# A change to a kernel

A Trainium2 kernel in raw Bass. Each change is traced through the code before it is run; then its result is given, and at the end why.

## The inputs

From the reference program:

~~~python
D_MODEL = 1024
BATCH = 1
SEQ = 512
DEPTH = 1
HG_HEADS = 8
HG_HEAD_DIM = 128
HG_WIDTH = HG_HEADS * HG_HEAD_DIM
HG_CHUNK = 64
LRU_WIDTH = D_MODEL
LRU_HEADS = 8
LRU_HEAD_DIM = LRU_WIDTH // LRU_HEADS
LRU_CONV = 4
LRU_C = 8.0
CONV_WIDTH = D_MODEL
CONV_KERNEL = 31
N_BRANCH = 3
D_FF = 2816
MIX_COLS = (4 * HG_WIDTH) + (2 * LRU_WIDTH) + (2 * CONV_WIDTH) + (N_BRANCH * D_MODEL)
_first_inputs = first_inputs
_narrow_inputs = first_inputs
GRID_W = 64
CTX_LEN = 256
A_HEADS = 8
A_HEAD_DIM = 64
D_A = A_HEADS * A_HEAD_DIM
LORA_W = 64
LORA_A = 64
LORA_G = 128
B_HEADS = 8
B_HEAD_DIM = 64
D_B = B_HEADS * B_HEAD_DIM
WIN_H = 8
WIN_W = 16
N_EXPERTS = 16
N_GROUPS = 4
EXPERTS_PER_GROUP = N_EXPERTS // N_GROUPS
TOP_K = 2
D_EXPERT = 512
RMS_EPS = 1e-6
GN_EPS = 64e-5
IN_SPLITS = (D_A, D_A, D_A, 2 * LORA_W, 2 * LORA_A, LORA_G, D_B, D_B, D_B, D_MODEL, D_MODEL)
IN_COLS = sum(IN_SPLITS)
IN_OFFSETS = tuple(int(o) for o in np.cumsum(IN_SPLITS)[:-1])
def setup_inputs(seed=0):
    out = dict(first_inputs(seed))
    for name, value in second_inputs(seed + 1).items():
        if name != "x":
            out[name + "_2"] = value
    return out
def setup_inputs(seed=0):
    import zlib
    import numpy as np
    out = dict(_drawn_inputs(seed))
    spreads = {}
    factors = {'cv_dw_b': 3.132,
     'cv_ln_g': 4.837,
     'cv_ln_b': 4.827,
     'ctx_2': 8.0,
     'c_ctx_2': 8.0,
     'mod_b_2': 8.0,
     'norm1_g_2': 8.0,
     'norm2_g_2': 37.686,
     'rw_w0_2': 43.512,
     'rw_w_lora_b_2': 64.0,
     'rw_a0_2': 64.0,
     'rw_a_lora_b_2': 64.0,
     'rw_k_k_2': 64.0,
     'rw_k_a_2': 64.0,
     'rw_r_k_2': 3.138,
     'rw_ln_g_2': 64.0,
     'rw_ln_b_2': 64.0,
     'na_q_g_2': 8.0,
     'na_k_g_2': 8.0,
     'na_rpb_2': 8.0,
     'proj_b_2': 7.306,
     'router_bias_2': 8.0}
    for name, (base, spread) in spreads.items():
        noise = np.random.default_rng([zlib.crc32(name.encode()), seed]).standard_normal(out[name].shape)
        drawn = base * np.exp(spread * noise) if base else spread * noise
        out[name] = jnp.asarray(drawn.astype(out[name].dtype))
    for name, factor in factors.items():
        out[name] = (out[name] * factor).astype(out[name].dtype)
    return out
~~~

## The kernel

This version passes the check below. Parts that the changes do not touch are left out, as marked.

~~~python
from contextlib import ExitStack
import numpy as np
import concourse.bass as bass
from concourse import mybir
ALU = mybir.AluOpType
ACT = mybir.ActivationFunctionType
AX = mybir.AxisListType
F32 = mybir.dt.float32
U32 = mybir.dt.uint32
F32R = mybir.dt.float32r
P = 128
T = 512
TC = 256
TA = T + TC
D = 1024
DT = D // P
FF = 2816
FT = FF // P
HEADS = 8
SLAB = 8
RING = 4
E = 16
DE = 512
NB = 23
SLOTS = NB * P
LEVELS = (64, 32, 16, 8, 4, 2, 1)
CONV = 31
PAR = [
    ("norm_ffn1", DT), ("norm_mix", DT), ("norm_ffn2", DT), ("norm_final", DT), ("norm1", DT), ("norm2", DT),
# ... lines 30 to 36 stand in the diff
for _n, _c in PAR:
    PAR_AT[_n] = _at
    _at += _c
# ... lines 40 to 46 stand in the diff
for _n, _c in PARTS:
    SLAB_AT[_n] = _at
    _at += _c
N_SLABS = _at
SPLIT_AT = {}
_at = 0
for _n, _c in PARTS:
    if _n in ("ffn1_in", "ffn1_out", "hv0", "hq0", "hv1", "hgrn", "lru", "ffn2_in", "ffn2_out", "merge", "mix_out", "in2", "v2", "gates", "proj", "out2"):
        SPLIT_AT[_n] = _at
        _at += _c
class Steps:
    def __init__(self, sem, names, base=0):
        self.sem, self.names, self.base = sem, names.split(), base
        assert len(set(self.names)) == len(self.names)
    def at(self, unit, name):
        return unit * len(self.names) + (self.base + self.names.index(name) + 1)
    def end(self, units):
        return self.base + units * len(self.names)
class Order:
    def __init__(self, sem, marks):
        self.sem = sem
        self.value = {mark: n + 1 for n, mark in enumerate(marks)}
        assert len(self.value) == len(marks)
    def at(self, name, unit):
# ... lines 71 to 77 stand in the diff
            return ctx.enter_context(nc.sbuf_tensor(name, shape, dt))
        def sem(name):
            return ctx.enter_context(nc.semaphore(name))
        place = {}
        def both_types(name, shape):
            at = (nc.sbuf_base + 31) // 32 * 32
            plain = sb(name, shape)
            place[name] = at
            return plain, nc.alloc_sbuf_tensor_at(name + "_r", shape, F32R, offset=at)
        ring, ring_r = both_types("ring", [P, RING, SLAB, P])
        resid, resid_r = both_types("resid", [P, DT, T])
        xn, xn_r = both_types("xn", [P, DT, T])
        pv = sb("pv", [P, NPAR])
        negpv = sb("negpv", [P, 1])
        ones = sb("ones", [P, P])
        ident = sb("ident", [P, P])
# ... lines 94 to 99 left out
        std = sb("std", [P, T])
        scr = sb("scr", [P, 32])
        mem_at = (nc.sbuf_base + 31) // 32 * 32
        mem = sb("mem", [P, 69 * T])
        def part_of_mem(name, first, shape, dt=F32R):
# ... lines 105 to 119 left out
        psum = ctx.enter_context(nc.psum_tensor("psum", [P, 8, T], F32))
        def col(name, i=0, n=1):
            a = PAR_AT[name]
            return pv[:, a + i:a + i + n] if isinstance(i, int) else pv[:, bass.ds(i + a, n)]
        slab_in = [sem(f"slab_in{r}") for r in range(RING)]
        slab_used = sem("slab_used")
        x_in = sem("x_in")
# ... lines 127 to 130 left out
        sq_ready = sem("sq_ready")
# ... lines 132 to 134 left out
        xn_ready = sem("xn_ready")
        resid_ready = sem("resid_ready")
# ... lines 137 to 145 left out
        hid_ready = sem("hid_ready")
# ... lines 147 to 151 left out
        def use_slab(pe, part, j, i=0, per=0):
            s, v = slab(part, j, i, per)
            pe.wait_ge(slab_in[s], v)
            return ring[:, s, :, :]
        def f(ap):
            return ap.bitcast(F32)
        def split_hi(act, part, j, i=0, per=0):
            w = use_slab(act, part, j, i, per)
            act.activation(WHI.get(part, whi)[:, (SLAB_AT[part] + j) % RING, :, :], w, ACT.Copy).then_inc(w_hi, 1)
# ... lines 161 to 173 left out
        def x_hi_act(act, norms, xh):
            for j in range(DT):
                act.wait_ge(xn_ready, DT * norms + j + 1)
                act.activation(xh[:, j, :], xn[:, j, :], ACT.Copy).then_inc(x_hi, 1)
        def x_lo_tile(dve, name, xh, j):
            dve.wait_ge(x_hi, INPUT_AT[name] + j + 1)
            dve.tensor_tensor(xn_r[:, j, :], xn[:, j, :], f(xh[:, j, :]), ALU.subtract).then_inc(x_lo, 1)
        def start_pool(pool):
            pool.memset(ones[:, :], 1.0).then_inc(const_ready, 1)
            pool.memset(ident[:, :], 0.0).then_inc(const_ready, 1)
# ... lines 184 to 210 left out
        def start_sync(sp):
            sp.dma_start(pv[:, :], par).then_inc(par_in, 16)
            sp.dma_start(resid[:, :, :], x_t).then_inc(x_in, 16)
        def stream_sync(sp):
            for r in range(RING):
                sp.dma_start(ring[:, r, :, :], stream[r]).then_inc(slab_in[r], 16)
            last = N_SLABS // RING * RING
            with sp.Fori(1, last // RING) as i:
                for r in range(RING):
                    sp.wait_ge(slab_used, i * RING + (r + 1 - RING))
                    sp.dma_start(ring[:, r, :, :], stream[i * RING + r]).then_inc(slab_in[r], 16)
            for g in range(last, N_SLABS):
                sp.wait_ge(slab_used, g + 1 - RING)
                sp.dma_start(ring[:, g % RING, :, :], stream[g]).then_inc(slab_in[g % RING], 16)
# ... lines 225 to 232 left out
        def start_dve(dve):
# ... lines 234 to 241 left out
            step(dve.reciprocal(lb[:, 1, :], lb[:, 0, :]).then_inc(v.sem, 1), "smx")
# ... lines 243 to 251 left out
            step(dve.reciprocal(scr[:, 24:32], scr[:, 0:8]).then_inc(v.sem, 1), "sp0")
# ... lines 253 to 259 left out
        def root(act, n):
            act.preload_act_table_set("natural_log_exp_and_others")
            act.wait_ge(sum_ready, n + 1)
            act.activation(std[:, :], psum[:, NORM_BANK[n], :], ACT.Ln, bias=eps[:, 0:1], scale=1.0 / D).then_inc(std_ready, 1)
            act.wait_ge(std_ready, n + 1)
            act.activation(std[:, :], std[:, :], ACT.Exp, scale=-0.5).then_inc(rstd_ready, 1)
        def norm_act(act, n, updates, ready=None, before=None):
            if not updates:
                act.wait_ge(x_in, 16)
                act.wait_ge(const_ready, N_CONST)
            for j in range(DT):
                if before is not None:
                    before(j)
                if updates:
                    act.wait_ge(ready or resid_ready, updates - DT + j + 1)
                act.activation(xn[:, j, :], resid[:, j, :], ACT.Square).then_inc(sq_ready, 1)
            root(act, n)
        def norm_sum(pe, n, j):
            pe.wait_ge(sq_ready, DT * n + j + 1)
            ins = pe.matmul(psum[:, NORM_BANK[n], :], ones[:, :], xn[:, j, :], start=j == 0, stop=j == DT - 1)
# ... lines 280 to 286 left out
        def norm_dve(dve, n, gain, target, xh=None, name=None):
            dve.wait_ge(rstd_ready, n + 1)
            for j in range(DT):
                dve.scalar_tensor_tensor(target[:, j, :], resid[:, j, :], col(gain, j), std[:, :],
                                         ALU.mult, ALU.mult).then_inc(xn_ready, 1)
                if xh is not None and j >= 2:
                    x_lo_tile(dve, name, xh, j - 2)
# ... lines 294 to 299 stand in the diff
            with pe.Fori(0, FT // 2) as i:
                for half in range(2):
                    pe.wait_ge(hid_ready, 2 * i + (base + half + 1))
                    for b in range(2):
                        w = use_split(pe, part, 2 * half + b, i, 4)
                        for k in range(DT):
                            if half == 0 and b == 0:
                                pe.wait_ge(x_lo, INPUT_AT[f"ffn{n + 1}"] + k + 1)
                            ins = product(pe, psum[:, 2 * half + b, :], w, k, ffn_xh[:, k, :], xn_r[:, k, :],
                                          k == 0, k == DT - 1)
                        ins.then_inc(slab_used, 1)
            part = f"ffn{n + 1}_out"
            def out_slab(k, j, i, per, start, stop):
# ... lines 313 to 315 left out
                ins.then_inc(slab_used, 1)
            pe.wait_ge(hid_ready, 2 + base + FT)
# ... lines 318 to 324 left out
            for m in range(DT):
                for k in (FT - 2, FT - 1):
                    w = use_split(pe, part, k)
                    ins = product(pe, psum[:, m, :], w, m, hid_hi[:, k, :], hid_lo[:, k, :], False, k == FT - 1)
                    if m == DT - 1:
                        ins.then_inc(slab_used, 1)
# ... lines 331 to 336 left out
        def ffn_act(act, n):
            base = n * FT
            part = f"ffn{n + 1}_in"
            split_hi(act, part, 0)
            split_hi(act, part, 1)
            x_hi_act(act, 2 * n, ffn_xh)
            with act.Fori(0, FT // 2) as i:
                for half in range(2):
                    split_hi(act, part, 2 * half + 2, i, 4)
                    split_hi(act, part, 2 * half + 3, i, 4)
                    act.wait_ge(slab_used, i * 4 + (SLAB_AT[part] + 2 * half + 2))
                    act.wait_ge(hid_ready, 2 * i + (base + half + 1))
# ... lines 349 to 357 stand in the diff
                for j in range(4):
                    split_lo(pool, part, j, i, 4)
            for j in range(3 * FT // 4 * 4, 3 * FT):
                split_lo(pool, part, j)
        def ffn_dve(dve, n):
            base = n * FT
            with dve.Fori(0, FT // 2) as i:
                for half in range(2):
                    dve.wait_ge(sig_ready, 2 * i + (base + half + 1))
                    dve.tensor_tensor(gu[:, half, :], gu[:, half, :], psum[:, 2 * half, :], ALU.mult).then_inc(sg_ready, 1)
                    dve.wait_ge(sg_ready, 2 * i + (base + half + 1))
                    dve.tensor_tensor(gu[:, half, :], gu[:, half, :], psum[:, 2 * half + 1, :], ALU.mult).then_inc(hraw_ready, 1)
# ... lines 370 to 375 stand in the diff
                else:
                    dve.wait_ge(slab_used, SLAB_AT[f"ffn{n + 1}_out"] + FT)
                dve.scalar_tensor_tensor(resid[:, m, :], psum[:, m, :], 0.5, resid[:, m, :],
                                         ALU.mult, ALU.add).then_inc(resid_ready, 1)
# ... lines 380 to 386 left out
        hval = mem[:, 8 * T:16 * T].rearrange("p (c d) -> p c d", c=4)
# ... lines 388 to 408 left out
        def hgrn_pool(pool):
            pool.dma_start(vb, vbias).then_inc(vb_in, 16)
            pool.memset(zero_row[:, :], 0.0).then_inc(zero_ready, 1)
            pool.wait_ge(zero_ready, 1)
            pool.dma_start(xs_dram.rearrange("(b p) d -> p b d", p=P),
                           zero_row[:, :].unsqueeze(1).to_broadcast([P, NB + 1, D])).then_inc(xs_zeroed, 16)
            pool.wait_ge(resid_ready, DT)
            for j in range(3):
                split_lo(pool, "hq0", j)
            pool.dma_start(spill, resid[:, :, :]).then_inc(mix_spilled, 16)
# ... lines 419 to 428 left out
        def hgrn_product(pe, bank, h, n):
# ... lines 430 to 434 left out
            ins.then_inc(slab_used, 1)
# ... lines 436 to 444 left out
        def hgrn_values(pe, g):
            for s in range(4):
# ... lines 447 to 458 left out
                ins.then_inc(slab_used, 1)
        def proj_done(eng, h, n):
            part, j = head_slab(h, n - 1)
            eng.wait_ge(slab_used, SLAB_AT[part] + j + 1)
# ... lines 463 to 523 left out
        def hgrn_act(act):
# ... lines 525 to 527 left out
            def query(h, count):
                proj_done(act, h, 1)
                act.wait_ge(hi.sem, hi.at(h - 1, "s7"))
                act.activation(hq, psum[:, 0, :], ACT.Sigmoid, bias=b(0, h)).then_inc(s, count)
            def gate(h, count):
                proj_done(act, h, 2)
                act.wait_ge(hv.sem, hv.at(h - 2, "y2"))
                act.activation(hgl[h % 2], psum[:, 1, :], ACT.Sigmoid, bias=b(3, h)).then_inc(s, count)
# ... lines 536 to 543 left out
            def head(h):
# ... lines 545 to 563 left out
                act.activation(hkdT, psum[:, 4, :], ACT.Copy).then_inc(s, 3 if last else 1)
# ... lines 565 to 576 left out
                act.activation(ho, psum[:, 4, :], ACT.Square).then_inc(s, 2 if last else 1)
# ... lines 578 to 829 left out
        def ln_root_act(act):
            s = ln_act.sem
            act.wait_ge(ln_pe.sem, ln_pe.at(0, "var"))
            act.activation(std[:, :], psum[:, 7, :], ACT.Ln, bias=eps[:, 1:2], scale=1.0 / D).then_inc(s, 1)
            act.wait_ge(s, ln_act.at(0, "lnv"))
            act.activation(std[:, :], std[:, :], ACT.Exp, scale=-0.5).then_inc(s, 1)
            for j in range(DT):
                act.wait_ge(ln_dve.sem, ln_dve.at(0, f"n{j}"))
                act.activation(lnsq[:, j, :], y_cv[:, j, :], ACT.Sigmoid, bias=col("cv_ln_b", j)).then_inc(s, 1)
        def lru_dve(dve):
# ... lines 840 to 844 left out
            def channels(j, last):
# ... lines 846 to 855 left out
                dve.wait_ge(la.sem, la.at(j, "sb"))
# ... lines 857 to 883 left out
                dve.wait_ge(la.sem, la.at(j, "mult"))
# ... lines 885 to 892 left out
        def late_taps(dve, first, n):
            for i in range(first, first + n):
                t, j = EARLY + i // DT, i % DT
                if i < DT:
                    dve.wait_ge(lv.sem, lv.end(DT))
# ... lines 898 to 901 left out
        def ln_centre_dve(dve):
            s = ln_dve.sem
            dve.wait_ge(ln_pe.sem, ln_pe.at(0, "mu"))
            dve.tensor_scalar(mu, psum[:, 6, :], 1.0 / D, None, ALU.mult).then_inc(s, 1)
# ... lines 906 to 923 left out
        def merge_pe(pe):
            for n in range(STEPS):
# ... lines 926 to 944 left out
                ins.then_inc(slab_used, 1)
# ... lines 946 to 950 left out
                ins.then_inc(slab_used, 1)
            for m in range(DT):
                pe.wait_ge(resid_ready, DT + m - 1)
# ... lines 954 to 958 left out
                ins.then_inc(slab_used, 1)
# ... lines 960 to 963 left out
        def merge_act(act):
# ... lines 965 to 969 left out
            def high(m):
                act.wait_ge(sum_dve, DT + m + 1)
                act.activation(mrg_hi[:, m, :], merged[:, m, :], ACT.Copy).then_inc(x_hi, 1)
            for n in range(STEPS):
                b, m = divmod(n, DT)
                act.wait_ge(slab_used, SLAB_AT["merge"] + 2 * n + 1)
                if n >= 2:
                    act.wait_ge(gated_dve, n - 1)
                act.activation(gt[:, n % 2, :], psum[:, 2 * (n % 3), :], ACT.Sigmoid,
                               bias=col("b_mix", (8 + b) * DT + m)).then_inc(gate_act, 1)
                next_slab(2 * n + 4)
                next_slab(2 * n + 5)
                if b == 0 and m >= 4:
                    if m == 4:
                        act.wait_ge(lv.sem, lv.end(DT))
                    for k in (2 * m - 8, 2 * m - 7):
                        act.activation(y_hi[1][:, k, :], y_lru[:, k, :], ACT.Copy).then_inc(y_hi_act, 1)
# ... lines 987 to 989 left out
                if n in (LN_STEP + 1, LN_STEP + 2):
                    for k in range(4 * (n - LN_STEP - 1), 4 * (n - LN_STEP)):
                        act.wait_ge(ln_dve.sem, ln_dve.at(0, f"y{k}"))
                        act.activation(y_hi[2][:, k, :], y_cv[:, k, :], ACT.Copy).then_inc(y_hi_act, 1)
# ... lines 994 to 996 left out
        def merge_dve(dve):
# ... lines 998 to 1003 left out
            for n in range(STEPS):
                b, m = divmod(n, DT)
                dve.wait_ge(slab_used, SLAB_AT["merge"] + 2 * n + 2)
# ... lines 1007 to 1031 left out
            for m in range(DT):
                dve.wait_ge(slab_used, SLAB_AT["mix_out"] + m + 1)
                dve.tensor_tensor(resid[:, m, :], psum[:, 6 + m % 2, :], resid[:, m, :], ALU.add).then_inc(resid_ready, 1)
        Z = mem[:, 0:23 * TA].rearrange("p (n t) -> p n t", t=TA)
        vB = mem[:, 17664:17664 + 6 * T].rearrange("p (n c) -> p n c", c=T)
        hc = mem[:, 20736:20736 + DT * TC].rearrange("p (k t) -> p k t", t=TC)
        N0 = 22784
        sqc = mem[:, N0:N0 + DT * TC].rearrange("p (k t) -> p k t", t=TC)
        stdc = mem[:, N0 + DT * TC:N0 + DT * TC + TC]
        yb = mem[:, N0:N0 + 4 * T].rearrange("p (k t) -> p k t", t=T)
# ... lines 1042 to 1055 stand in the diff
        cn_pe = sem("ctxnorm_pe")
        cn_dve = sem("ctxnorm_dve")
        in2_act = sem("in2_act")
        in2_dve = sem("in2_dve")
        v2_act = sem("v2_act")
        v2_dve = sem("v2_dve")
        spilled = sem("spilled")
# ... lines 1063 to 1118 stand in the diff
            def shifted(j):
                dve.wait_ge(mid, DT * (n - 4) + j + 1)
                dve.tensor_scalar(xn[:, j, :], xn[:, j, :], shift(j), None, ALU.add).then_inc(xn_ready, 1)
            def low(j):
                if n == 4:
                    dve.wait_ge(x_hi, INPUT_AT["in2"] + j + 1)
                    dve.tensor_tensor(xn_r[:, j, :], xn[:, j, :], f(xh2[:, j, :]), ALU.subtract).then_inc(x_lo, 1)
# ... lines 1126 to 1134 left out
        def rstd_dve(dve, n):
            dve.wait_ge(rstd_ready, n + 1)
        def block2_pool(pool):
            pool.wait_ge(resid_ready, 3 * DT)
            pool.dma_start(shared[:, 0:11 * P], masks).then_inc(mask_in, 16)
            pool.dma_start(hc, ctx_t).then_inc(ctx_in, 16)
            pool.wait_ge(xn_ready, 4 * DT)
            pool.dma_start(spill, resid[:, :, :]).then_inc(spilled, 16)
# ... lines 1143 to 1153 left out
        qk_act = Order(sem("qk_act"), [("sq", 0), ("sq", 1), ("root", 0), ("sq", 2), ("root", 1), ("sq", 3), ("root", 2),
# ... lines 1155 to 1158 left out
        def qk_sum(pe, n):
# ... lines 1160 to 1162 left out
            else:
                pe.wait_ge(qk_act.sem, qk_act.at("root", n - 1))
# ... lines 1165 to 1169 left out
        def qk_square(act, n):
# ... lines 1171 to 1179 left out
            act.activation(qk_scratch(n), src, ACT.Square).then_inc(qk_act.sem, 1)
# ... lines 1181 to 1188 left out
        def qk_norm(dve, n):
            rstd = qk_scratch(n)
            dve.wait_ge(qk_act.sem, qk_act.at("root", n))
            dve.reciprocal(rstd, rstd).then_inc(qk_dve.sem, 1)
            dve.wait_ge(qk_dve.sem, qk_dve.at("inv", n))
            z = Z[:, NORMED[n], 0:T] if n < 4 else Z[:, NORMED[n], :]
            dve.scalar_tensor_tensor(z, z, col("q_g") if n < 4 else col("k_g"), rstd, ALU.mult, ALU.mult).then_inc(qk_dve.sem, 1)
        def block2_pe(pe):
            for t in range(23):
# ... lines 1198 to 1212 left out
                ins.then_inc(slab_used, 1)
# ... lines 1214 to 1217 left out
            for s in range(4):
# ... lines 1219 to 1229 left out
                ins.then_inc(slab_used, 1)
# ... lines 1231 to 1234 left out
        def block2_act(act):
            split_hi(act, "in2", 0)
            split_hi(act, "in2", 1)
            for j in range(DT):
                act.wait_ge(xn_ready, 4 * DT + j + 1)
                act.activation(xh2[:, j, :], xn[:, j, :], ACT.Copy).then_inc(x_hi, 1)
            split_hi(act, "in2", 2)
            split_hi(act, "in2", 3)
            for j in range(DT):
                act.wait_ge(cn_dve, 2 + DT + j)
                act.activation(hch[:, j, :], hc[:, j, :], ACT.Copy).then_inc(x_hi, 1)
            for t in range(23):
                act.wait_ge(slab_used, SLAB_AT["in2"] + t + 1)
                act.activation(Z[:, IN2[t], 0:T], psum[:, t % 2, :], ACT.Copy).then_inc(in2_act, 1)
                if t + 4 < 23:
                    split_hi(act, "in2", t + 4)
                else:
                    split_hi(act, "v2", t + 4 - 23)
# ... lines 1253 to 1258 left out
            for n in range(3):
                split_hi(act, "gates", n)
            act.wait_ge(slab_used, SLAB_AT["v2"] + 4)
            for tt in range(3):
                act.activation(vB[:, tt, :], psum[:, tt, :], ACT.Copy).then_inc(v2_act, 1)
            na_act(act)
            rwkv_act(act)
# ... lines 1266 to 1283 stand in the diff
            for j in range(DT):
                dve.wait_ge(cn_dve, 2 + j)
                dve.tensor_scalar(hc[:, j, :], hc[:, j, :], modv[:, j, 1:2], None, ALU.add).then_inc(cn_dve, 1)
            for j in range(DT):
                dve.wait_ge(x_hi, INPUT_AT["ctx"] + j + 1)
                dve.tensor_tensor(hcl[:, j, :], hc[:, j, :], f(hch[:, j, :]), ALU.subtract).then_inc(x_lo, 1)
            for t in range(23):
                if IN2[t] in BOTH:
                    u = t - 4
                    dve.wait_ge(slab_used, SLAB_AT["in2"] + t + 1)
# ... lines 1294 to 1296 left out
            dve.wait_ge(slab_used, SLAB_AT["v2"] + 4)
# ... lines 1298 to 1326 left out
        def na_pool(pool):
            def biases(p):
# ... lines 1329 to 1333 left out
                for hh in range(2):
                    pool.dma_start(rb[p % 2][:, hh, :, :], rpb[2 * p + hh].rearrange("p (j c) -> p j c", j=16)).then_inc(rb_in, 16)
# ... lines 1336 to 1339 left out
            def store(n):
                pool.wait_ge(gate_tanh, n + 1)
                pool.dma_start(gates_dram[:, n, :], tanh_sb[n % 2]).then_inc(gate_stored[n % 2], 16)
# ... lines 1343 to 1356 left out
        def na_pe(pe):
            def scores(g):
                p, hh, qt = pair(g), head(g), rows(g)
                r = slice(64 * hh, 64 * hh + 64)
                if g == 0:
                    pe.wait_ge(qk_dve.sem, qk_dve.end())
# ... lines 1363 to 1380 left out
            def values(g):
# ... lines 1382 to 1385 left out
                first = pair(g) * P + 64 * head(g)
# ... lines 1387 to 1395 left out
            def gate(g, part):
                n, first = g // 2, 4 * (g % 2) + 2 * part
# ... lines 1398 to 1402 left out
                if first == DT - 2:
                    ins.then_inc(slab_used, 1)
# ... lines 1405 to 1416 left out
        def na_act(act):
            def probs(g):
                u = g % 8
                act.wait_ge(na_d.sem, na_d.at("n", g))
                act.activation(sc[:, g % 2, :], sc[:, g % 2, :], ACT.Exp, bias=stat[:, 1, u:u + 1],
                               accum_out=stat[:, 2, u:u + 1]).then_inc(na_a.sem, 1)
            def out(p):
                act.wait_ge(na_p.sem, na_p.at("y", p))
                act.activation(yb[:, p, :], psum[:, 4, :], ACT.Copy).then_inc(na_a.sem, 1)
            def gate(n):
                act.wait_ge(slab_used, SLAB_AT["gates"] + n + 1)
# ... lines 1428 to 1431 left out
            for g in range(UNITS):
                act.wait_ge(na_p.sem, na_p.at("t", g))
                act.activation(pT[:, g % 2, 0:T], psum[:, 4, :], ACT.Copy).then_inc(na_a.sem, 1)
# ... lines 1435 to 1443 left out
        def na_dve(dve):
# ... lines 1445 to 1467 left out
            for g in range(UNITS):
# ... lines 1469 to 1472 left out
                dve.reciprocal(stat[:, 3, u:u + 1], stat[:, 2, u:u + 1]).then_inc(s, 1)
# ... lines 1474 to 1479 left out
        L = 64
        W8 = 8 * L
        regions = {"a": [15 * TA, N0], "b": [N0 + 4 * T, 69 * T]}
        def take(n, where):
            lo, hi_ = regions[where]
            assert lo + n <= hi_, (where, n)
            regions[where][0] += n
            return mem[:, lo:lo + n]
# ... lines 1488 to 1521 left out
        class Marks:
# ... lines 1523 to 1528 left out
            def at(self, c, n):
                return self.value[c, n]
            def end(self):
# ... lines 1532 to 1692 left out
        def rwkv_pe(pe):
# ... lines 1694 to 1708 left out
            def tiles(n, bank, *terms, start=None, at=None):
                first = n * L if at is None else at
# ... lines 1711 to 1910 left out
        def rwkv_dve(dve):
# ... lines 1912 to 1946 left out
            def cumulate(c, d):
# ... lines 1948 to 1951 left out
                cs, sw = csb[:, 4 * L * d:4 * L * (d + 1)], sgb[d][:, 0:4 * L]
# ... lines 1953 to 1990 left out
            def level_x(c, l):
                for d in range(2):
                    wait(pe_l, c, f"W{l}{d}")
                    wait(dve_m, c, "X") if l == 1 else wait(dve_l, c, f"x{l - 1}{d}")
                    first = 4 * L if l == 5 else 0
# ... lines 1996 to 2152 left out
            dve.wait_ge(xa.sem, xa.at(0, "std"))
# ... lines 2154 to 2520 left out
        def moe_act(act):
# ... lines 2522 to 2533 left out
            def h_high(b):
                act.wait_ge(hT_done, b + 1)
                act.activation(hh[:, :, :], psum[:, 2, :].rearrange("p (k t) -> p k t", t=P), ACT.Copy).then_inc(hh_done, 1)
            def store(b, used):
# ... lines 2538 to 2540 left out
                for n in range(2):
                    act.activation(y_t[:, n * T:(n + 1) * T], psum[:, 5 + n, :], ACT.Copy).then_inc(y_out, 1)
                act.wait_ge(y_out, b * 2 + 2)
                act.dma_start(ys_dram[bass.ds(b * P, P), :], y_t[:, :]).then_inc(y_st, 16)
            x_high(0, 0)
            act.wait_ge(e_used, 4)
            act.activation(sig_t[:, :], psum[:, 0, :], ACT.Sigmoid).then_inc(sig_done, 1)
            x_high(1, 1)
            hi_part(act, 0, 1)
            def block(b, odd):
# ... lines 2551 to 2555 left out
                act.activation(sig_t[:, :], psum[:, 0, :], ACT.Sigmoid).then_inc(sig_done, 1)
# ... lines 2557 to 2570 left out
        def router_dve(dve):
# ... lines 2572 to 2596 left out
            dve.reciprocal(score, score).then_inc(s, 1)
# ... lines 2598 to 2613 left out
            dve.tensor_scalar(g4(pen), ing.unsqueeze(2).to_broadcast([P, 16, 4]), -1.0, 3.0e38, ALU.add, ALU.mult).then_inc(s, 1)
# ... lines 2615 to 2632 left out
            dve.reciprocal(inv, den).then_inc(s, 1)
            T_("gate", "inv", g16(gate), g16(gate), inv.unsqueeze(2).to_broadcast([P, 4, E]), ALU.mult)
            e128, cnt, over, cum, before, rel = r16[0:6]
# ... lines 2636 to 2654 left out
            dve.tensor_scalar(before, before, 128.0, 1920.0, ALU.mult, ALU.add).then_inc(s, 1)
# ... lines 2656 to 2679 left out
        def moe_dve(dve):
# ... lines 2681 to 2727 left out
            for m in range(DT):
                dve.wait_ge(back_pe, m + 1)
                dve.scalar_tensor_tensor(resid[:, m, :], psum[:, m, :], modv[:, 5 * DT + m, 0:1], resid[:, m, :],
# ... lines 2731 to 2740 left out
            ffn_pool(pool, 0)
            hgrn_pool(pool)
            lru_pool(pool)
            ffn_pool(pool, 1)
            block2_pool(pool)
# ... lines 2746 to 2752 stand in the diff
            hgrn_act(act)
            lru_act(act)
            merge_act(act)
            norm_act(act, 2, 16, before=lambda j: split_hi(act, "mix_out", j + 4) if j < 4 else None)
            ffn_act(act, 1)
# ... lines 2758 to 2766 left out
            ffn_pe(pe, 1)
            mod_and_norms_pe(pe)
            block2_pe(pe)
        @block.vector
# ... lines 2771 to 2778 stand in the diff
            hgrn_dve(dve)
            lru_dve(dve)
            merge_dve(dve)
            norm_dve(dve, 2, "norm_ffn2", xn, ffn_xh, "ffn2")
            ffn_dve(dve, 1)
            norm_dve(dve, 3, "norm_final", resid)
            block2_dve(dve)
def columns(v):
    v = np.asarray(v)
    return v.reshape(-1, P).T
def k_slabs(w):
    w = np.asarray(w)
    m = w.shape[1] // P
    return w.reshape(DT, P, m, P).transpose(2, 1, 0, 3)
def constants():
    a, b = np.arange(P)[:, None], np.arange(P)[None, :]
# ... lines 2795 to 2797 left out
    first = np.clip(q - 8, 0, 48)
# ... lines 2799 to 2804 left out
    return np.concatenate([m.astype(np.float32) for m in out], axis=1)
# ... lines 2806 to 2821 left out
    return np.concatenate([w, bias, order], axis=1)
def expert_slabs(i):
    first = np.stack([i["moe_w1_2"][0], i["moe_w3_2"][0]], axis=1).reshape(E, 2, 4, 2, P, DE)
    first = first.transpose(0, 1, 2, 4, 3, 5).reshape(E, 8, P, 2 * DE)
    second = i["moe_w2_2"][0].reshape(E, 4, P, D)
    return np.concatenate([first, second], axis=1).reshape(12 * E, P, D)
def lay_out(inputs):
    i = {k: np.asarray(v) for k, v in inputs.items()}
    parts = []
    def ffn(w_in, w_out):
        s = k_slabs(w_in)
        parts.append(s.reshape(2, FT, P, SLAB, P).transpose(1, 0, 2, 3, 4).reshape(2 * FT, P, SLAB, P))
        parts.append(w_out.reshape(FT, P, SLAB, P))
    ffn(i["ffn1_w_in"][0], i["ffn1_w_out"][0])
    mix = k_slabs(i["w_in_mix"][0]).reshape(11, DT, P, SLAB, P)
    heads = mix[[0, 3, 1]].transpose(1, 0, 2, 3, 4).reshape(-1, P, SLAB, P)
    values = i["w_in_mix"][0][:, 2048:3072].reshape(4, 2, P, 2, 4, P).transpose(3, 0, 2, 1, 4, 5).reshape(2, 4, P, SLAB, P)
    parts.extend([heads[0:3], values[0], values[1], heads[3:]])
    parts.append(mix[[4, 5, 6, 7]].transpose(1, 0, 2, 3, 4).reshape(-1, P, SLAB, P))
    branch = np.stack([k_slabs(i["w_branch"][0, b]) for b in range(3)])
# ... lines 2842 to 2848 stand in the diff
    gates = k_slabs(in2[:, 3456:5504]).reshape(2, DT, P, SLAB, P)
    proj = np.concatenate([i["proj_a_2"][0], i["proj_b_2"][0]])
    parts.append(gates.transpose(1, 0, 2, 3, 4).reshape(-1, P, SLAB, P))
    parts.append(k_slabs(proj))
    parts.append(k_slabs(i["w_out_2"][0]))
    stream = np.concatenate(parts)
    assert stream.shape[0] == N_SLABS, (stream.shape, N_SLABS)
    two = lambda v: np.concatenate([v, v])
    table = {
        "norm_ffn1": i["norm_ffn1"], "norm_mix": i["norm_mix"], "norm_ffn2": i["norm_ffn2"],
        "norm_final": i["norm_final"], "norm1": i["norm1_g_2"], "norm2": i["norm2_g_2"], "b_mix": i["b_in_mix"],
        "lb_logits": i["hgrn_lb_logits"], "hg_norm": i["hg_norm"], "lru_conv_w": i["lru_conv_w"],
        "lru_conv_b": i["lru_conv_b"], "gate_b": i["lru_gate_b"], "lambda": i["lru_lambda"], "cv_w": i["cv_dw_w"],
# ... lines 2862 to 2868 stand in the diff
        c = columns(table[name])
        assert c.shape == (P, n), name
        cols.append(c)
    return {
# ... lines 2873 to 2878 stand in the diff
        "ctx_t": i["ctx_2"][0].T.reshape(DT, P, TC).transpose(1, 0, 2),
        "rpb": bias_rows(i["na_rpb_2"][0]),
        "router_w": router_rows(i),
        "lora": lora_rows(i),
        "experts": expert_slabs(i),
    }
def kernel(**inputs):
    import concourse.bacc as bacc
    from concourse.bass_utils import run_bass_kernel_spmd
    arrays = {name: np.ascontiguousarray(a) for name, a in lay_out(inputs).items()}
    nc = bacc.Bacc("TRN2", target_bir_lowering=False, num_devices=1)
    args = {name: nc.dram_tensor(name, list(a.shape), F32, kind="ExternalInput").ap() for name, a in arrays.items()}
    args["spill"] = nc.dram_tensor("spill", [P, DT, T], F32).ap()
    args["gates_dram"] = nc.dram_tensor("gates_dram", [P, 2 * DT, T], F32).ap()
    args["xs_dram"] = nc.dram_tensor("xs_dram", [SLOTS + P, D], F32).ap()
    args["ys_dram"] = nc.dram_tensor("ys_dram", [SLOTS, D], F32).ap()
    args["out"] = nc.dram_tensor("out", [P, DT, T], F32, kind="ExternalOutput").ap()
# ... lines 2896 to 2899 left out
~~~

## The check

Each version is built for the chip and then run in the instruction-level simulator with its race detector on. The run must end, and the outputs must be finite and agree with the reference within bounds. A version can fail by a data race, a semaphore race, a deadlock, NaN or inf, wrong values, a read of memory that it has not written, or a refusal by the build. The simulator fills memory that was never written with NaN and refuses most reads of bytes that still belong to an earlier tile.

## Change 1, to the kernel above

~~~diff
--- before.py
+++ after.py
@@ -30,7 +30,7 @@
     ("b_mix", 88), ("lb_logits", DT), ("hg_norm", 1), ("lru_conv_w", 4 * DT), ("lru_conv_b", DT),
     ("gate_b", 2 * DT), ("lambda", DT), ("cv_w", CONV * DT), ("cv_b", DT), ("cv_ln_g", DT), ("cv_ln_b", DT),
     ("mod_b", 48), ("w0", 8), ("a0", 8), ("k_k", 4), ("k_a", 4), ("r_k", 4), ("ln_g", 4), ("ln_b", 4),
-    ("q_g", 1), ("k_g", 1), ("c", 2 * DT),
+    ("q_g", 1), ("k_g", 1),
 ]
 PAR_AT = {}
 _at = 0
@@ -40,7 +40,7 @@
 NPAR = _at
 PARTS = [("ffn1_in", 2 * FT), ("ffn1_out", FT), ("hq0", 3), ("hv0", 4), ("hv1", 4),
          ("hgrn", 3 * HEADS - 3), ("lru", 4 * DT), ("merge", 6 * DT),
-         ("mix_out", DT), ("ffn2_in", 2 * FT), ("ffn2_out", FT), ("mod", 48), ("in2", 23), ("v2", 4),
+         ("mix_out", DT), ("ffn2_in", 2 * FT), ("ffn2_out", FT), ("in2", 23), ("v2", 4),
          ("gates", 2 * DT), ("proj", DT), ("out2", DT)]
 SLAB_AT = {}
 _at = 0
@@ -71,7 +71,7 @@
         return self.value[name, unit]
     def end(self):
         return len(self.value)
-def hybrid_block_kernel(nc, stream, par, x_t, vbias, gate_w, masks, ctx_t, rpb, router_w, lora, experts, spill, gates_dram, xs_dram, ys_dram, out):
+def hybrid_block_kernel(nc, stream, par, x_t, mod_w, c_rows, vbias, gate_w, masks, ctx_t, rpb, router_w, lora, experts, spill, gates_dram, xs_dram, ys_dram, out):
     ctx = ExitStack()
     with ctx:
         def sb(name, shape, dt=F32):
@@ -294,6 +294,54 @@
             if xh is not None:
                 x_lo_tile(dve, name, xh, DT - 2)
                 x_lo_tile(dve, name, xh, DT - 1)
+        MOD_SPLIT = (0, 20, 48)
+        MOD_BOTH = 2 * DT
+        mraw = sb("mraw", [P, 48, 2])
+        mod_wb = [mem[:, (44 + 2 * b) * T:(46 + 2 * b) * T] for b in range(4)]
+        mod_c = mem[:, 54 * T:58 * T].rearrange("p (s k) -> p s k", s=2)
+        mod_t = [mem[:, 58 * T:60 * T], mem[:, 52 * T:54 * T]]
+        mod_in = [sem(f"mod_w_in{b}") for b in range(4)]
+        mod_mul = sem("mod_silu_and_products")
+        mod_sum = sem("mod_sigmoid_and_sums")
+        def MOD_AT(m, s):
+            return (2 * m + s if m < MOD_BOTH else MOD_BOTH + m) + (2 if m < MOD_SPLIT[1] else 4)
+        def mod_vectors(m):
+            return range(2) if m < MOD_BOTH else range(1)
+        def mod_load(act, m, n):
+            if m - 4 >= MOD_SPLIT[n]:
+                act.wait_ge(mod_mul, MOD_AT(m - 3, 0))
+            act.dma_start(mod_wb[m % 4], mod_w[m]).then_inc(mod_in[m % 4], 16)
+        def mod_act(act, n):
+            first, end = MOD_SPLIT[n], MOD_SPLIT[n + 1]
+            act.dma_start(mod_c, c_rows).then_inc(x_in, 16)
+            for m in range(first, first + 4):
+                mod_load(act, m, n)
+            act.wait_ge(x_in, 16 * (n + 2))
+            act.wait_ge(hid_ready, 2 + (n + 1) * FT)
+            for s in range(2):
+                act.activation(mod_t[s], mod_c[:, s, :], ACT.Sigmoid).then_inc(mod_sum, 1)
+            for m in range(first, end):
+                g = m - first
+                for s in mod_vectors(m):
+                    t = mod_t[MOD_AT(m, s) % 2]
+                    act.wait_ge(mod_mul, MOD_AT(m, s) + 1)
+                    act.activation(t, t, ACT.Copy, accum_out=mraw[:, m, s:s + 1]).then_inc(mod_sum, 1)
+                if m + 4 < end:
+                    mod_load(act, m + 4, n)
+                if g < FT - 2:
+                    split_hi(act, f"ffn{n + 1}_out", 2 + g)
+        def mod_products_dve(dve, n):
+            before = MOD_AT(MOD_SPLIT[n], 0)
+            for s in range(2):
+                dve.wait_ge(mod_sum, before - 1 + s)
+                dve.tensor_tensor(mod_c[:, s, :], mod_c[:, s, :], mod_t[s], ALU.mult).then_inc(mod_mul, 1)
+            dve.wait_ge(mod_mul, before)
+            for m in range(MOD_SPLIT[n], MOD_SPLIT[n + 1]):
+                dve.wait_ge(mod_in[m % 4], 16 * (m // 4 + 1))
+                for s in mod_vectors(m):
+                    at = MOD_AT(m, s)
+                    dve.wait_ge(mod_sum, at - 1)
+                    dve.tensor_tensor(mod_t[at % 2], mod_wb[m % 4], mod_c[:, s, :], ALU.mult).then_inc(mod_mul, 1)
         def ffn_pe(pe, n):
             part = f"ffn{n + 1}_in"
             base = n * FT
@@ -349,9 +397,7 @@
                     act.activation(gu[:, half, :], psum[:, 2 * half, :], ACT.Sigmoid).then_inc(sig_ready, 1)
                     act.wait_ge(hraw_ready, 2 * i + (base + half + 1))
                     act.activation(hid_hi[:, 2 * i + half, :], gu[:, half, :], ACT.Copy).then_inc(hhi_ready, 1)
-            with act.Fori(0, 5) as i:
-                for j in range(4):
-                    split_hi(act, f"ffn{n + 1}_out", 2 + j, i, 4)
+            mod_act(act, n)
         def ffn_pool(pool, n):
             part = f"ffn{n + 1}_in"
             with pool.Fori(0, 3 * FT // 4) as i:
@@ -370,6 +416,7 @@
                     dve.wait_ge(hhi_ready, 2 * i + (base + half + 1))
                     dve.tensor_tensor(hid_lo[:, 2 * i + half, :], gu[:, half, :], f(hid_hi[:, 2 * i + half, :]),
                                       ALU.subtract).then_inc(hid_ready, 1)
+            mod_products_dve(dve, n)
             for m in range(DT):
                 if m < DT - 1:
                     dve.wait_ge(ffo_ready, (DT - 1) * n + m + 1)
@@ -1042,14 +1089,11 @@
         same_head = shared[:, 0:P]
         two_ident = shared[:, P:P + 64]
         window = shared[:, P + 64:2 * P]
-        cs = sb("cs", [P, 2 * DT])
         modv = sb("modv", [P, 48, 2])
         gm1 = sb("gm1", [P, DT, 2])
         gm2 = sb("gm2", [P, DT])
         mask_in = sem("mask_in")
         ctx_in = sem("ctx_in")
-        cs_act = sem("cs_act")
-        cs_dve = sem("cs_dve")
         mod_dve = sem("mod_dve")
         mid = sem("norm_mid")
         cn_act = Steps(sem("ctxnorm_act"), " ".join(f"q{j}" for j in range(DT)) + " std")
@@ -1063,56 +1107,23 @@
         xh2 = part_of_mem("xh2", 49 * T, [DT, T])
         hch = part_of_mem("hch", 44 * T + T // 2, [DT, TC])
         hcl = part_of_mem("hcl", 20736, [DT, TC])
-        modrow = mem[0:2, 0:48 * P]
-        row_pe = sem("mod_row_pe")
-        row_act = sem("mod_row_act")
-        turned = sem("mod_turned")
-        def mod_rows(pe, groups):
-            for n in groups:
-                if n >= 2:
-                    pe.wait_ge(row_act, n - 1)
-                for j in range(4):
-                    w = use_slab(pe, "mod", 4 * n + j).rearrange("p a c -> p (a c)")
-                    for kk in range(2):
-                        k = 2 * j + kk
-                        ins = pe.matmul(psum[0:2, 2 + n % 2, :], cs[:, k:k + DT + 1:DT], w[:, kk * T:(kk + 1) * T],
-                                        start=k == 0, stop=k == DT - 1)
-                    ins.then_inc(slab_used, 1)
-        def mod_turn(pe, groups):
-            for n in groups:
-                pe.wait_ge(row_act, n + 1)
-                for m in range(4 * n, 4 * n + 4):
-                    ins = pe.transpose(psum[:, 6, 2 * m:2 * m + 2], modrow[:, m * P:(m + 1) * P], ident[0:2, 0:2])
-            return ins
         def mod_and_norms_pe(pe):
-            pe.wait_ge(resid_ready, 2 * DT + 4)
-            pe.wait_ge(cs_dve, 1)
-            mod_rows(pe, range(0, 7))
             norm_pe(pe, 4)
             for j in range(DT):
                 pe.wait_ge(cn_act.sem, cn_act.at(0, f"q{j}"))
                 ins = pe.matmul(psum[:, 5, 0:TC], ones[:, :], sqc[:, j, :], start=j == 0, stop=j == DT - 1)
             ins.then_inc(cn_pe, 1)
-            mod_rows(pe, range(7, 12))
-            mod_turn(pe, range(12)).then_inc(turned, 1)
         def mod_and_norms_act(act):
-            def take(groups):
-                for n in groups:
-                    act.wait_ge(slab_used, SLAB_AT["mod"] + 4 * n + 4)
-                    act.activation(modrow[:, n * T:(n + 1) * T], psum[0:2, 2 + n % 2, :], ACT.Copy).then_inc(row_act, 1)
             norm_act(act, 3, 3 * DT)
-            take((0, 1, 2, 3))
+            for j in range(DT):
+                act.wait_ge(xn_ready, 3 * DT + j + 1)
+                act.activation(xn[:, j, :], resid[:, j, :], ACT.Square).then_inc(sq_ready, 1)
+            root(act, 4)
             act.wait_ge(ctx_in, 16)
             for j in range(DT):
                 act.activation(sqc[:, j, :], hc[:, j, :], ACT.Square).then_inc(cn_act.sem, 1)
-            for j in range(DT):
-                act.wait_ge(xn_ready, 3 * DT + j + 1)
-                act.activation(xn[:, j, :], resid[:, j, :], ACT.Square).then_inc(sq_ready, 1)
-            take((4, 5, 6))
-            root(act, 4)
             act.wait_ge(cn_pe, 1)
             act.activation(stdc, psum[:, 5, 0:TC], ACT.Sqrt, bias=eps[:, 0:1], scale=1.0 / D).then_inc(cn_act.sem, 1)
-            take(range(7, 12))
         def mod_norm_dve(dve, n, gain, shift):
             def scaled(j):
                 dve.scalar_tensor_tensor(xn[:, j, :], resid[:, j, :], gain(j), std[:, :], ALU.mult, ALU.mult).then_inc(mid, 1)
@@ -1266,18 +1277,18 @@
             merge2_act(act)
             moe_act(act)
         def block2_dve(dve):
-            rstd_dve(dve, 4)
-            dve.wait_ge(cn_act.sem, cn_act.at(0, "std"))
-            dve.reciprocal(stdc, stdc).then_inc(cn_dve, 1)
-            dve.wait_ge(turned, 1)
-            dve.tensor_tensor(modv[:, :, :], psum[:, 6, 0:96].rearrange("p (m s) -> p m s", s=2),
+            dve.wait_ge(mod_sum, MOD_AT(48, 0))
+            dve.tensor_tensor(modv[:, :, :], mraw[:, :, :],
                               col("mod_b", 0, 48).unsqueeze(2).to_broadcast([P, 48, 2]), ALU.add).then_inc(mod_dve, 1)
             dve.wait_ge(mod_dve, 1)
             dve.scalar_tensor_tensor(gm1[:, :, :], modv[:, DT:2 * DT, :], 1.0,
                                      col("norm1", 0, DT).unsqueeze(2).to_broadcast([P, DT, 2]), ALU.add, ALU.mult).then_inc(mod_dve, 1)
             dve.scalar_tensor_tensor(gm2[:, :], modv[:, 4 * DT:5 * DT, 0], 1.0, col("norm2", 0, DT), ALU.add, ALU.mult).then_inc(mod_dve, 1)
             dve.wait_ge(mod_dve, 3)
+            rstd_dve(dve, 4)
             mod_norm_dve(dve, 4, lambda j: gm1[:, j, 0:1], lambda j: modv[:, j, 0:1])
+            dve.wait_ge(cn_act.sem, cn_act.at(0, "std"))
+            dve.reciprocal(stdc, stdc).then_inc(cn_dve, 1)
             dve.wait_ge(cn_dve, 1)
             for j in range(DT):
                 dve.scalar_tensor_tensor(hc[:, j, :], hc[:, j, :], gm1[:, j, 1:2], stdc, ALU.mult, ALU.mult).then_inc(cn_dve, 1)
@@ -2746,7 +2757,6 @@
         @block.scalar
         def _(act):
             start_act(act)
-            act.activation(cs[:, :], col("c", 0, 2 * DT), ACT.Sigmoid).then_inc(cs_act, 1)
             norm_act(act, 0, 0)
             ffn_act(act, 0)
             norm_act(act, 1, 8)
@@ -2771,8 +2781,6 @@
         def _(dve):
             dve.sem_inc(hid_ready, 2)
             start_dve(dve)
-            dve.wait_ge(cs_act, 1)
-            dve.tensor_tensor(cs[:, :], cs[:, :], col("c", 0, 2 * DT), ALU.mult).then_inc(cs_dve, 1)
             norm_dve(dve, 0, "norm_ffn1", xn, ffn_xh, "ffn1")
             ffn_dve(dve, 0)
             norm_dve(dve, 1, "norm_mix", xn, xh1, "mix")
@@ -2842,7 +2850,6 @@
     parts.append(np.stack([mix[8:11], branch], axis=2).reshape(-1, P, SLAB, P))
     parts.append(k_slabs(i["w_out_mix"][0]))
     ffn(i["ffn2_w_in"][0], i["ffn2_w_out"][0])
-    parts.append(i["mod_w_2"][0].reshape(4, 2, P, 12, T).transpose(3, 0, 2, 1, 4).reshape(48, P, SLAB, P))
     in2 = i["w_in_2"][0]
     parts.append(k_slabs(in2[:, 0:2944])[[15, 16, 17, 18, 19, 20, 21, 22, *range(4, 14), 0, 1, 2, 3, 14]])
     parts.append(in2[:, 2944:3456].reshape(4, 2, P, 4, P).transpose(0, 2, 1, 3, 4).reshape(4, P, SLAB, P))
@@ -2862,7 +2869,6 @@
         "cv_b": i["cv_dw_b"], "cv_ln_g": i["cv_ln_g"], "cv_ln_b": i["cv_ln_b"], "mod_b": i["mod_b_2"],
         "w0": i["rw_w0_2"], "a0": i["rw_a0_2"], "k_k": i["rw_k_k_2"], "k_a": i["rw_k_a_2"], "r_k": i["rw_r_k_2"],
         "ln_g": i["rw_ln_g_2"], "ln_b": i["rw_ln_b_2"], "q_g": two(i["na_q_g_2"][0]), "k_g": two(i["na_k_g_2"][0]),
-        "c": np.stack([i["c_2"][0], i["c_ctx_2"]]),
     }
     cols = []
     for name, n in PAR:
@@ -2873,6 +2879,8 @@
         "stream": stream,
         "par": np.concatenate(cols, axis=1),
         "x_t": i["x"][0].T.reshape(DT, P, T).transpose(1, 0, 2),
+        "mod_w": i["mod_w_2"][0].reshape(D, 48, P).transpose(1, 2, 0),
+        "c_rows": np.broadcast_to(np.stack([i["c_2"][0].reshape(D), i["c_ctx_2"].reshape(D)]), (P, 2, D)),
         "vbias": np.broadcast_to(i["b_in_mix"][0, 2048:3072], (P, D)),
         "gate_w": i["lru_gate_w"][0].transpose(2, 1, 0, 3),
         "masks": constants(),
~~~

### Trace

1. The diff, hunk by hunk.
   - `PAR` drops `("c", 2 * DT)`; `PARTS` drops `("mod", 48)`; the signature gains `mod_w, c_rows`.
   - New `mod_*` block: `mraw` [P,48,2]; in `mem`, `mod_wb` 44T-52T, `mod_t[1]` 52T-54T, `mod_c` 54T-58T, `mod_t[0]` 58T-60T; semaphores `mod_in[0..3]`, `mod_mul`, `mod_sum`; two more rounds on `x_in`.
   - `ffn_act`: the Fori of splits becomes `mod_act(act, n)`; `ffn_dve` gains `mod_products_dve`.
   - `cs`, `cs_act`, `cs_dve`, `modrow`, `row_pe`, `row_act`, `turned`, `mod_rows`, `mod_turn` and `take` go. ACT now runs `root(act, 4)` before the context squares.
   - `block2_dve` reads `mraw` instead of PSUM bank 6, and reorders the reciprocal of `stdc`.
   - Host: `mod` slabs and `c` go; `mod_w` and `c_rows` arrive.

2. Stream. The sum of `PARTS` is now 311 (was 359), so `last` is 308 and slabs 308-310 go to the tail. The removed count 48 is a multiple of RING = 4, so the slots of in2 and later keep their residue. `SPLIT_AT` never listed "mod". The host list loses the matching part. This closes.

3. Host shapes. `reshape(D, 48, P).transpose(1, 2, 0)` gives [48, P, D], so `mod_w[m]` is 128 rows of 1024 elements and `mod_wb` is 2T = 1024 wide. `c_rows` is (P, 2, D), and `mod_c` is 4T = 2 x 1024. Row p of tile m is output column 128m + p, as `columns` lays out `mod_b`. Correct.

4. Counts of `mod_mul` and `mod_sum`. MOD_AT(0,0) = 2, (0,1) = 3, (15,1) = 33, (16,0) = 34, (19,0) = 37, (20,0) = 40, (47,0) = 67, (48,0) = 68.
   - n = 0: two sigmoids bring `mod_sum` to 1, 2; two silu products bring `mod_mul` to 1, 2. Product at=2 makes `mod_mul` 3, which ACT awaits as MOD_AT + 1; its sum makes `mod_sum` 3, which DVE awaits as at - 1 for at=4, the next user of `mod_t[0]`. The last is m=19, both at 38.
   - n = 1: sigmoids give 39 and 40, which DVE awaits as before - 1 + s = 39, 40. Product at=40 gives 41. The last gives 68. `block2_dve` awaits 68. All meet.

5. Weight buffers. Is a `mod_wb` slot overwritten while read? Load 4 waits `mod_mul` >= MOD_AT(1,0) = 4, the second product of m=0. Load 24 waits MOD_AT(21,0) = 41, the product of m=20. `mod_in[m % 4]` is awaited at 16 x (m//4 + 1): m=0 at 16, m=16 at 80, m=20 at 96. Each load follows the DVE wait for the previous one on that semaphore, so no two in-flight DMAs share it, the hazard the Trainium skill's DMA page warns of. `x_in` goes 16, 32, 48, each awaited by ACT before it issues the next. This closes.

6. Deadlock. `mod_act` interleaves `split_hi(act, ..., 2 + g)` for g = 0..19, tiles 2..21, the same twenty as the Fori. Such a split needs its slab, hence PE's use of the slab four earlier. PE needs `hid_ready`, which DVE has finished raising before `mod_products_dve`, and splits already issued. DVE waits only on ACT sigmoids and sums, DMAs and its own silu products. In n = 1 the tiles m = 40..47 run without splits. No cycle in the printed lines.

7. Overlaps in `mem`. The first loads are issued after ACT's loop, which has waited for all 44 slabs of ffn_in. The sigmoids wait `hid_ready` 2 + (n+1)*FT. The places of `ffn_xh`, `gu` and `whi` are left out, so freedom of 44T-60T cannot be fully shown.
   Afterwards: `hc` covers 20736-22784, that is 40.5T-44.5T, and overlaps `mod_wb[0]`, last read by m=44, at=64. DVE awaits `mod_sum` 65 before at=66, and ACT raised it after `mod_mul` 65; Pool loads `hc` only after `resid_ready` 24, which DVE raises later. `sqc` 44.5T-48.5T is written by ACT after it has waited `mod_mul` 68. `xh2` 49T-57T is written after `xn_ready`, which in block 2 follows DVE's wait on `mod_sum` 68. These close.

8. Norms. ACT squares `resid` into `xn` after `xn_ready`, runs root 4, then writes `sqc`. PE sums norm 4 first, then the context norm into bank 5, so orders match. `root` overwrites `std` only after `xn_ready` of all eight norm-3 tiles. The PE wait on `resid_ready` 2*DT + 4 guarded the banks of the removed `mod_rows`; bank 5 is now reached only after ACT's `ctx_in` wait, behind Pool's `resid_ready` 24. The moved reciprocal still raises `cn_dve` to 1 before its wait.

9. Who writes `mraw`? The only printed writer is `act.activation(t, t, ACT.Copy, accum_out=mraw[:, m, s:s + 1])` inside `for s in mod_vectors(m)`. `mod_vectors` returns `range(2)` only for m < 16, else `range(1)`. Trips: m=0 writes columns (0,0), (0,1); m=15 writes (15,0), (15,1); m=16 writes (16,0) only; m=47 writes (47,0) only. Written: 32 + 32 = 64 of 96 columns.
   The reader is `dve.tensor_tensor(modv[:, :, :], mraw[:, :, :], ...)`, all 96. So `mraw[:, 16:48, 1]`, 32 columns on every partition, is read with no writer. `mraw` is a name introduced by this diff, and no added line fills it. The old source, `psum[:, 6, 0:96]`, was written for both vectors by the transposes.

10. Does anything downstream use the missing half? `gm1` takes `modv[:, DT:2 * DT, :]`, m = 8..15, both written. `gm2` takes column 0. The context shift uses `modv[:, j, 1:2]` for j < 8. The printed later reader uses `modv[:, 5 * DT + m, 0:1]`. The unwritten columns therefore need not reach an output. That spares the values but not the read: the check names a read of unwritten memory as a failure by itself, and the bytes are NaN as the DVE takes them.

11. Legality of new operands: the ACT DMA queue, in-place ACT Copy with an accumulator, and DVE adds from SBUF are all ordinary. `mraw` adds 384 bytes per partition, against 64 bytes from `cs` and 64 from `pv`; the whole total cannot be formed from the printed lines.

12. Weighing. The counts, buffers and order of the new pipeline hold. The one certain fault is the full-width read of `mraw` at the head of `block2_dve`, met on every schedule. The forecast is a refusal for reading memory never written; the same bytes seen as NaN on the way is the nearest alternative, and a pass remains only if unused NaN columns go unnoticed.

Verdict before the run: it reads memory that it has not written, or goes out of bounds (chance of passing: 12 in 100).

### Result

The version read memory that it had not written, or went out of bounds.

~~~text
RuntimeError: Attempt to read data for sbuf tensor mraw (id: 32) accessed memory that's partially uninitialized
~~~

## Trying a fix

Step 9 already found this fault: the message names `mraw`, whose columns `mraw[:, 16:48, 1]` have no writer because `mod_vectors` gives one vector from `MOD_BOTH` = 16 on, yet the first add of `block2_dve` reads all 96. The add must read only the 64 written columns.

~~~diff
--- before.py
+++ after.py
@@ -1279,6 +1279,8 @@
         def block2_dve(dve):
             dve.wait_ge(mod_sum, MOD_AT(48, 0))
-            dve.tensor_tensor(modv[:, :, :], mraw[:, :, :],
-                              col("mod_b", 0, 48).unsqueeze(2).to_broadcast([P, 48, 2]), ALU.add).then_inc(mod_dve, 1)
+            dve.tensor_tensor(modv[:, :, 0], mraw[:, :, 0], col("mod_b", 0, 48), ALU.add).then_inc(mod_mul, 1)
+            dve.wait_ge(mod_mul, MOD_AT(48, 0) + 1)
+            dve.tensor_tensor(modv[:, 0:MOD_BOTH, 1], mraw[:, 0:MOD_BOTH, 1],
+                              col("mod_b", 0, MOD_BOTH), ALU.add).then_inc(mod_dve, 1)
             dve.wait_ge(mod_dve, 1)
             dve.scalar_tensor_tensor(gm1[:, :, :], modv[:, DT:2 * DT, :], 1.0,
~~~

Both adds now read only columns that ACT wrote. The first raises `mod_mul` from 68 to 69, after ACT's last wait for 68, so `mod_dve` keeps its counts 1 to 3. The printed readers take column 1 only below m = 16. The risks are a left-out reader of the other columns of `modv`, and a later fault that the stop hid. The first half of the kernel ran, so a pass is likely. Chance of passing: 80 in 100.

The patched version passed the check.

The pass confirms that the add now stays within the written columns, and that `mod_mul` can rise to 69; the patched version was not run on a chip. The patch cures the fault and keeps the whole new pipeline. It orders slightly more than needed: `dve.wait_ge(mod_mul, MOD_AT(48, 0) + 1)` stands before the second add, whose columns are disjoint from the first's, and could stand after it. Readers of `modv` in left-out lines were guessed at; the run met no fault there.

## Why change 1 failed

The deciding rule is the check's own: a VectorE `tensor_tensor` that reads memory never written fails, whether or not its result is used. Before the change, `mod_turn` transposed both vectors for all 48 values of m into the 96 columns of PSUM bank 6, so the full-width add had a writer for each column it read.

On a chip (not run) the stray columns would land in `modv[:, 16:48, 1]`. The printed readers take `gm1` from m = 8 to 15, the context shift from m below 8, and column 0 elsewhere, so likely only the checker objects; readers in left-out lines cannot be excluded.

The trace in hindsight. The forecast was right, by the real cause. Steps 9 and 10 decided it, and both hold. Step 7 rested partly on left-out lines, the places of `ffn_xh`, `gu` and `whi`; step 11 could not form the space total. The patched version keeps the whole `mod_act` pipeline unchanged and passes, which settles step 7's doubts for the simulator only.

To carry over. When a change makes a producer loop skip part of a new buffer, as `mod_vectors(m)` does here, count the elements written and compare them with the extent of every read, even where the extra results are never used.
